# A change to a kernel

A Trainium2 kernel in raw Bass. Each change is traced through the code before it is run; then its result is given, and at the end why.

## The inputs

From the reference program:

~~~python
D_MODEL = 1024
BATCH = 1
SEQ = 256
DEPTH = 2
N_A_LAYERS = DEPTH // 2
N_B_LAYERS = DEPTH - N_A_LAYERS
CONV_WIDTH = 3
D_FF = 2816
N_HEADS = 8
QK_NOPE_DIM = 128
QK_ROPE_DIM = 64
V_HEAD_DIM = 128
Q_LORA_RANK = 512
KV_LORA_RANK = 256
ROPE_THETA = 10000.0
RMS_EPS = 1e-6
Q_BLOCK = 128
DEPTH_2 = 1
GRID_W = 64
CTX_LEN = 256
N_MIXERS = 3
EPS = 1e-6
D_FF_2 = 4 * D_MODEL
N_DIRS = 2
GLA_HEADS = 4
GLA_DK = D_MODEL // 2
GLA_DV = D_MODEL
GLA_HK = GLA_DK // GLA_HEADS
GLA_HV = GLA_DV // GLA_HEADS
GLA_IN = 2 * GLA_DK + 2 * GLA_DV
GLA_GATE_RANK = 16
GLA_TAU = 16.0
GLA_CHUNK = 64
MLSTM_HEADS = 4
MLSTM_INNER = 2 * D_MODEL
MLSTM_HD = MLSTM_INNER // MLSTM_HEADS
MLSTM_QKV_BLOCK = 4
MLSTM_N_BLOCKS = MLSTM_INNER // MLSTM_QKV_BLOCK
MLSTM_CONV = 4
MLSTM_CHUNK = 64
POOL_WINDOWS = (2, 4, 8, 16)
POOL_GROUP = D_MODEL // len(POOL_WINDOWS)
_drawn_inputs = setup_inputs
def setup_inputs(seed=0):
    out = dict(first_inputs(seed))
    for name, value in second_inputs(seed + 1).items():
        if name != "x":
            out[name + "_2"] = value
    return out
def setup_inputs(seed=0):
    import zlib
    import numpy as np
    out = dict(_drawn_inputs(seed))
    spreads = {}
    factors = {'b_mix_norm': 8.0,
     'b_q_norm': 8.0,
     'kv_in_norm': 8.0,
     'kv_norm': 8.0,
     'ffn_norm': 3.268,
     'final_norm': 2.715,
     'ada_b_2': 3.254,
     'norm1_g_2': 6.989,
     'norm2_g_2': 19.681,
     'gla_b_a_2': 6.241,
     'gla_g_head_2': 8.0,
     'final_g_2': 7.732}
    for name, (base, spread) in spreads.items():
        noise = np.random.default_rng([zlib.crc32(name.encode()), seed]).standard_normal(out[name].shape)
        drawn = base * np.exp(spread * noise) if base else spread * noise
        out[name] = jnp.asarray(drawn.astype(out[name].dtype))
    for name, factor in factors.items():
        out[name] = (out[name] * factor).astype(out[name].dtype)
    return out
~~~

## The kernel

This version passes the check below. Parts that the changes do not touch are left out, as marked.

~~~python
from contextlib import ExitStack, contextmanager
import numpy as np
import concourse.bass as bass
from concourse import mybir
F32 = mybir.dt.float32
F32R = mybir.dt.float32r
ALU = mybir.AluOpType
ACT = mybir.ActivationFunctionType
AX = mybir.AxisListType
P = 128
T = 256
D = 1024
DC = D // P
FF = 2816
FC = FF // P
HEADS = 8
HP = HEADS // 2
# ... lines 18 to 35 left out
PHASES = [("mix_in", 3 * DC), ("mix_out", DC), ("up0", 2 * FC), ("down0", 3 * DC), ("dkv", 3), ("dq", 4),
          ("ukv", 4), ("uq", 6), ("attn_out", DC), ("up1", 2 * FC), ("down1", 3 * DC),
          ("ctx_gate", 1), ("ctx_k", 4), ("gate", 1), ("gla_q", 4), ("gla_k", 4), ("gla_v", 8), ("ctx_v", 8),
# ... lines 39 to 41 left out
PHASE_AT = {name: sum(n for _, n in PHASES[:i]) for i, (name, _) in enumerate(PHASES)}
assert PHASE_AT["up0"] % RING == 0 and LEAD == RING - 1
def stream_order():
    after = {}
    for j in range(DC):
        after[LEAD + 3 * j + 2] = [j]
    for u, n in ((PHASE_AT["uq"] + 4, 1), (PHASE_AT["uq"] + 5, 1), (PHASE_AT["attn_out"], 1), (PHASE_AT["attn_out"] + 1, 5)):
        first = sum(len(t) for v, t in after.items() if PHASE_AT["uq"] <= v < u)
        after[u] = list(range(first, first + n))
    late = iter([*range(2 * DC, 3 * DC), *range(4 * DC, 5 * DC)])
    for u, n in ((8, 1), (12, 1), (16, 1), (20, 1), (29, 1), (33, 1), (34, 1), (35, 1), (36, 1), (37, 1), (38, 2), (39, 2),
                 (40, 2)):
        after[PHASE_AT["ctx_gate"] + u] = [next(late) for _ in range(n)]
    for j in range(8):
        after[PHASE_AT["mlp_up"] + LEAD + 4 * j + 3] = [5 * DC + j]
# ... lines 57 to 64 left out
SIDE_TILES = [*range(DC, 2 * DC), *range(3 * DC, 4 * DC)]
SIDE_BEHIND = {PHASE_AT["down0"] + u: s for s, u in enumerate((0, 2, 4, 6, 10, 13, 16, 18))}
SIDE_BEHIND |= {PHASE_AT["down1"] + u: DC + s for s, u in enumerate((1, 2, 4, 5, 11, 12, 14, 15))}
assert sorted([n for kind, n in ORDER if kind == "a"] + SIDE_TILES) == sorted([*range(ADA_TILES), *range(DC)])
HEAD_UNITS, ROTARY_UNITS = (0, 2, 3, 5), (1, 4)
VEC = {}
for _name, _n in [("g_mix0", 8), ("g_ffn0", 8), ("g_kvin", 8), ("g_mix1", 8), ("g_q", 4), ("g_kv", 2),
                  ("g_ffn1", 8), ("g_fin1", 8), ("g_n1", 8), ("g_n2", 8), ("g_fin2", 8), ("g_head", 8),
# ... lines 73 to 122 left out
def program(nc, stream, xT, ctxT, vec, cst, rot, wa2, crow, out):
# ... lines 124 to 126 left out
    with ctx:
# ... lines 128 to 167 left out
        EARLY = 2 * HEADS * T + HEADS * T + HP * T + HEADS * T + 2 * T + 2 * D + 4 * RQ * T + 4 * RK * T + 6 * T + 3 * 3 * P + 24
        stage = ExitStack()
        sb("down_held", 2 * FC * T + 4 * (T + 2) + 8 * T, F32, stage)
        side = sb("side", SIDE * D, F32, stage)
        stage.close()
        stage = ExitStack()
        ohi = sb("ohi", HEADS * T, F32R, stage)
        olo = sb("olo", HEADS * T, F32R, stage)
        qn = sb("qn", HEADS * T, F32, stage)
        qr = sb("qr", HP * T, F32, stage)
        kn = sb("kn", HEADS * T, F32, stage)
# ... lines 179 to 250 left out
        pe_units = ev("pe_units")
# ... lines 252 to 281 left out
        def _(sp):
# ... lines 283 to 320 left out
            for name in ("down0", "down1"):
                first = POS[PHASE_AT[name]] // RING * RING
                with sp.Fori(0, (first - done) // RING) as g:
                    load_group(g * RING + done, g * RING + done - RING)
                done = -(-POS[PHASE_AT[name] + 3 * DC] // RING) * RING
# ... lines 326 to 335 left out
        def _(pool):
            pool.wait_ge(pe_units, PHASE_AT["dkv"])
# ... lines 338 to 344 left out
        def _(pe):
# ... lines 346 to 353 left out
            def slot_of_next_unit():
# ... lines 355 to 357 left out
                if per and u >= PHASE_AT["mlp_down"]:
# ... lines 359 to 362 left out
            def units(n, K, hi, lo, sizes=(BLK,), lag=RING, chunks=None, then=None, after=0, final=None, both=None):
                blk, begin = 0, 0
                if chunks is not None and then is None:
# ... lines 366 to 368 left out
                    for k in range(K):
                        c.take(chunks)
                        for j, slot in enumerate(pair):
# ... lines 372 to 376 left out
                            if k == K - 1:
                                c.sig(last, pe_units)
                    blk, begin = 2 * K, 2
                for j in range(begin, n):
# ... lines 381 to 399 left out
                    c.sig(last, pe_units)
# ... lines 401 to 403 left out
            def looped(times, n, K, hi, lo, sizes=(BLK,), lag=RING, final=None, both=None):
                t = tile[0]
                tiles_per[0] = sum(sizes[j % len(sizes)] for j in range(n)) // K
                with c.loop(times, {"unit": n, pe_units: n}):
                    units(n, K, hi, lo, sizes, lag, final=final, both=both)
                tile[0] = t + times * tiles_per[0]
            def moving(parts, hi, lo, between={}, n_tiles=4, banks=(0, 1, 2, 3)):
                for j, unit in enumerate(parts):
# ... lines 412 to 423 left out
                    c.sig(last, pe_units)
# ... lines 425 to 483 left out
            def query_unit(n):
                slot = slot_of_next_unit()
                for j in range(2):
                    if n == 0:
                        pe.wait_ge(tile_read, tile[0] - 2 * RING + j + 1)
                    elif n in (2, 5):
                        pe.wait_ge(ev("rotary_read"), 4 * (n // 5) + 2 * (j + 1))
                    else:
                        pe.wait_ge(ev("heads_read"), 2 * (n // 2 if n == 1 else n - 2) + j + 1)
                    for k in range(RQ):
                        dst = ps[j][:, 0:T]
                        w = slice(slot * D + (j * RQ + k) * P, slot * D + (j * RQ + k + 1) * P)
                        pe.matmul(dst, whi[:, w], at(chi, k), start=(k == 0), stop=False)
                        pe.matmul(dst, whi[:, w], at(clo, k), start=False, stop=False)
                        last = pe.matmul(dst, wlo[:, w], at(chi, k), start=False, stop=(k == RQ - 1))
                    if j == 0:
                        last.then_inc(ev("query_half"), 1)
                c.sig(last, pe_units)
# ... lines 502 to 535 left out
                o, p0 = ps[4 + hd % 2 * 3], hd % 2 * 3 * P
                pe.matmul(o[:, 0:T], vv[:, hd * P:(hd + 1) * P], pt[:, p0:p0 + T], start=True, stop=False)
                pe.matmul(o[:, P:T], vv[:, D + hd * P:D + (hd + 1) * P], pt[:, p0 + T:p0 + 3 * P], start=False, stop=True)\
                    .then_inc(ev("head_out"), 1)
            pair = []
            def out_chunk(k):
                if k == 0:
                    pair.extend(slot_of_next_unit() for _ in range(2))
                c.take(x_ready)
                for j, slot in enumerate(pair):
                    dst = ps[j][:, 0:T]
                    w = slice(slot * D + k * P, slot * D + (k + 1) * P)
                    pe.matmul(dst, whi[:, w], at(ohi, k), start=(k == 0), stop=False)
                    pe.matmul(dst, whi[:, w], at(olo, k), start=False, stop=False)
                    last = pe.matmul(dst, wlo[:, w], at(ohi, k), start=False, stop=(k == HEADS - 1))
                    if k == HEADS - 1:
                        c.sig(last, pe_units)
            assert tile[0] % RING == 0
            for n in range(3):
                query_unit(n)
            swap(0)
            query_unit(3)
            pe.wait_ge(tile_read, tile[0])
            pe.wait_ge(ev("mask_parts"), 2)
            scores(0)
            scores(1)
            for hd in range(HEADS + 1):
# ... lines 563 to 570 stand in the diff
                    out_chunk(hd - 3)
                if hd < HEADS:
                    turn(hd)
                    if hd + 2 < HEADS:
                        scores(hd + 2)
                if hd >= 1:
                    values(hd - 1)
            out_chunk(6)
            out_chunk(7)
            pe.wait_ge(ev("ctx_summed"), 2)
            stat_of([csq_c[:, 0:T], csq_c[:, T:2 * T]])
            tile[0] += 2
            units(DC - 2, DC, ohi, olo)
            units(4, DC, xhi, xlo, chunks=x_ready, then=stat)
            looped(FC // 2 - 1, 4, DC, xhi, xlo)
            c.take(y_ready, FC - LATE)
            c.n["y_ready"] += LATE
            looped(2, 12, FC, yhi, ylo, (8, 8, 6), final=c.n["y_ready"])
            def gate_logits(n, d):
                i = 2 * n + d
                pe.wait_ge(ev("gate_in"), n + 1)
                pe.wait_ge(ev("gate_weights"), 2)
                if i:
                    pe.wait_ge(ev("gate_bank_read"), (0, 1, 4, 5)[i])
                for b in range(2):
                    last = pe.matmul(ps[5 + b][:, :], t1[:, b * P:(b + 1) * P], wa2r[:, d * 512:(d + 1) * 512],
# ... lines 597 to 698 left out
            def gla_out_chunks(first, last):
# ... lines 700 to 704 left out
                for j, slot in enumerate(three):
# ... lines 706 to 711 left out
                    if last == DC:
                        c.sig(done, pe_units)
# ... lines 714 to 761 left out
            pe.wait_ge(ev("last_square"), 1)
# ... lines 763 to 765 left out
        def _(act):
# ... lines 767 to 769 left out
            def hi(n=1):
                for _ in range(n):
                    u = c.n.get("hi_ready", 0)
                    if u >= UNITS:
                        return
                    s = u % RING
                    pos, step = c.position(u, c.per.get("hi_ready", 0))
                    r = pos % RING
                    assert step % RING == 0
                    landed = 16 * (pos // RING + 1)
                    if step:
                        landed = c.i * (16 * step // RING) + landed
                    act.wait_ge(raw_ready[r], landed)
                    if u >= RING:
                        act.wait_ge(pe_units, c.value(hi_ready, 1 - RING))
                    c.sig(act.activation(whi[:, s * D:(s + 1) * D], raw[:, r * D:(r + 1) * D], ACT.Copy), hi_ready)
# ... lines 786 to 833 left out
            def resid(units_per, gain, gained=None, beside_ctx=False, ahead=0, last_square=None):
                per = {hi_ready: 4 * units_per, tile_read: 4, sq_ready: 8 if gained else 4}
                if gain:
                    per[xhi_ready] = 4
                def four(i):
                    for m in range(4):
                        if not (ahead and i * 4 + m < ahead):
                            hi(units_per)
                        for k in ctx_chunks(beside_ctx, i * 4 + m):
                            c.take(ev("zc_raw"))
                            c.sig(act.activation(at(zhi, k), at(c32, k), ACT.Identity,
                                                 bias=mod[:, 6 * DC + k:6 * DC + k + 1]), ev("zc_hi"))
                        settled()
                        c.take(tile_read)
                        if gain:
                            c.sig(act.activation(at(xhi, i * 4 + m), at(h, i * 4 + m), ACT.Copy,
                                                 scale=vt[:, bass.ds(i * 4 + (VEC[gain][0] + m), 1)]), xhi_ready)
                        if last_square and m == 3 and i == 1:
                            act.wait_ge(ssum_ready, c.value(sq_ready, -1))
                            act.activation(at(sq, 1), at(h, DC - 1), ACT.Square).then_inc(ev(last_square), 1)
                            continue
                        square(h, i * 4 + m, 0 if gained else m)
                        if gained:
                            square(h, i * 4 + m, 1, vt_col(i * 4 + (VEC[gained][0] + m)))
                if ahead or beside_ctx or last_square:
                    four(0)
                    four(1)
                else:
                    with c.loop(2, per) as i:
                        four(i)
# ... lines 864 to 902 left out
            resid(1, "g_ffn0")
# ... lines 904 to 906 left out
            resid(3, "g_kvin")
            hi()
            sqrt_stat(D)
            act.dma_start(c32[:, :], ctxT).then_inc(ev("ctx_loaded"), 16)
            def latent_hi(first, last):
                for k in range(first, last):
                    c.sig(act.activation(at(ohi, k), at(h, k), ACT.Copy, scale=col("g_mix1", k)), xhi_ready)
            hi()
            latent_hi(0, 4)
            latent_hi(4, 8)
            hi()
            c.take(tile_read, 2)
            act.activation(ksq[:, :], kf[:, :], ACT.Square).then_inc(ev("kv_squares"), 1)
            hi(2)
            sqrt_stat(RK * P)
            hi()
            act.wait_ge(ev("kv_normed"), 1)
            act.activation(khi[:, :], kf[:, :], ACT.Copy).then_inc(ev("khi_ready"), 1)
            hi(2)
            c.take(tile_read, 6)
            act.activation(csq[:, :], cf[:, :], ACT.Square).then_inc(ev("q_squares"), 1)
            hi()
            sqrt_stat(RQ * P)
            hi()
            act.wait_ge(ev("q_normed"), 1)
            act.activation(chi[:, :], cf[:, :], ACT.Copy).then_inc(ev("chi_ready"), 1)
            hi()
            act.wait_ge(pe_units, PHASE_AT["uq"])
# ... lines 935 to 944 stand in the diff
                        act.wait_ge(pe_units, PHASE_AT["uq"] + n + 1)
                    act.activation(at(qn, 2 * p + j), ps[j][:, 0:T], ACT.Copy, scale=QK_SCALE)\
                        .then_inc(ev("heads_read"), 1)
            def exps(hd):
                act.wait_ge(ev("negmax"), hd + 1)
                m0 = hd % 3 * 8
                for q in range(2):
                    s0 = hd % 3 * 3 * P + q * P
                    last = act.activation(sm[:, s0:s0 + (q + 1) * P], ps[2 + hd % 2][:, q * P:q * P + (q + 1) * P], ACT.Exp,
                                          bias=mx[:, m0 + q:m0 + 1 + q], accum_out=mx[:, m0 + 4 + q:m0 + 5 + q])
                last.then_inc(ev("exps"), 1)
            def turned_out(hd):
                act.wait_ge(ev("turned"), hd + 1)
                if hd >= 2:
                    act.wait_ge(ev("head_out"), hd - 1)
                act.activation(pt[:, hd % 2 * 3 * P:(hd % 2 + 1) * 3 * P], ps[5 + hd % 2][:, 0:3 * P], ACT.Copy)\
                    .then_inc(ev("turned_read"), 1)
            def head_hi(hd):
                act.wait_ge(ev("head_out"), hd + 1)
                c.sig(act.activation(at(ohi, hd), ps[4 + hd % 2 * 3][:, 0:T], ACT.Copy), xhi_ready)
# ... lines 965 to 971 stand in the diff
            hi()
            act.wait_ge(ev("ctx_loaded"), 16)
            ctx_square(0)
            hi()
            ctx_square(1)
            heads_out(1)
            for half in range(2):
                act.activation(t1[96:GATE_ROWS, half * P:(half + 1) * P], ones[96:GATE_ROWS, :], ACT.Copy)
            act.activation(wa2r[:, :], wa2s[:, :], ACT.Copy, scale=cst_of("all_but_bias")[0:GATE_ROWS, :])\
                .then_inc(ev("gate_weights"), 1)
            hi()
            heads_out(2)
            exps(0)
            exps(1)
            for hd in range(HEADS):
                if hd == 2:
                    heads_out(3)
                turned_out(hd)
                if hd == 0:
                    hi()
                if hd >= 3:
                    head_hi(hd - 1)
                if hd == 5:
                    hi()
                if hd + 2 < HEADS:
                    exps(hd + 2)
                if hd in (1, 2):
                    head_hi(hd - 1)
                if hd == HEADS - 2:
                    act.activation(spare[:, 0:1], ones[:, 0:1], ACT.Sqrt)
            head_hi(HEADS - 1)
# ... lines 1003 to 1006 left out
            resid(1, "g_ffn1", ahead=3)
# ... lines 1008 to 1010 left out
            resid(3, None, "g_fin1", beside_ctx=True)
# ... lines 1012 to 1018 left out
            c.n["pe_units"] = PHASE_AT["ctx_gate"]
            def result(n_units, width=T):
                if n_units:
                    c.take(pe_units, n_units)
# ... lines 1023 to 1131 left out
            def r_out(m):
                c.take(pe_units)
# ... lines 1134 to 1171 left out
            resid(1, None, last_square="n2_square", ahead=1)
            sqrt_columns(D)
            modulated(xhi, 3 * DC)
            c.n["pe_units"] = UNITS - 2 * MC
            with c.loop(2, {hi_ready: 16, pe_units: 16, tile_read: 16, y_f32: 16, yhi_ready: 16}) as i:
# ... lines 1177 to 1180 left out
                for j in range(16):
                    hi()
                    c.take(pe_units)
# ... lines 1184 to 1190 left out
            def mlp_down(first, last=False):
                for m in range(2):
                    hi(4)
                    if last and m == 1:
# ... lines 1195 to 1199 left out
                        act.activation(at(sq, 1), at(h, DC - 1), ACT.Square).then_inc(ev("last_square"), 1)
                        act.wait_ge(ev("last_square"), 1)
# ... lines 1202 to 1210 left out
        def _(dve):
            c = Counts(dve)
            tile = [0]
            def lo(n=1):
                for _ in range(n):
                    u = c.n.get("unit", 0)
                    if u >= UNITS:
                        return
                    w = slice(u % RING * D, (u % RING + 1) * D)
                    pos = c.n.get("slots_done", 0)
                    assert ORDER[pos] == ("w", u)
                    r = slice(pos % RING * D, (pos % RING + 1) * D)
                    c.take(hi_ready)
                    c.sig(dve.tensor_tensor(wlo[:, w], raw[:, r], whi[:, w], ALU.subtract), slots_done)
                    c.n["unit"] = u + 1
# ... lines 1226 to 1228 left out
            def result(n_units, width=T):
                if n_units:
                    c.take(pe_units, n_units)
# ... lines 1232 to 1249 left out
            def clear_sum():
                link(dve.memset(ssum[:, :], 0.0))
# ... lines 1252 to 1292 left out
            def side_dot(s, i, t, of_context):
                landed = 16 * (s // SIDE + 1)
                if i is not None:
                    landed = i * (16 * DC // 2 // SIDE) + landed
                tile_w = side[:, s % SIDE * D:(s % SIDE + 1) * D]
                dve.wait_ge(side_ready[s % SIDE], landed)
                def into(k):
                    return moda[:, k:k + 1] if isinstance(k, int) else moda[:, bass.ds(k, 1)]
                if of_context:
                    c.again(ada_spent)
                    c.sig(dve.scalar_tensor_tensor(out=ada_junk, in0=tile_w, scalar=1.0, in1=cr_ctx, op0=ALU.mult,
                                                   op1=ALU.mult, accum_out=into(t + 48)), ada_spent)
                c.sig(dve.scalar_tensor_tensor(out=tile_w, in0=tile_w, scalar=1.0, in1=cr[:, :], op0=ALU.mult,
                                               op1=ALU.mult, accum_out=into(t)), side_done)
            def dot():
                ada_dot(ORDER[c.n["slots_done"]][1])
            def lo_and_dots(n):
                for _ in range(n):
                    lo()
                    while ORDER[c.n["slots_done"]][0] == "a":
                        dot()
            def ffn_up(conv):
# ... lines 1315 to 1321 left out
                    c.sig(dve.tensor_tensor(at(ylo, k), at(prod, f), at(yhi, k), ALU.subtract), y_ready)
                def steps(i, first):
                    for j in range(4):
                        older = not (first and j == 0)
                        if older:
                            w = i * 12 + (base + 3 * j - 3)
                            tap_one((j - 1) % 4, vt_col(w + 1))
                        c.sig(dve.tensor_tensor(U[:, j * (T + 2) + 2:(j + 1) * (T + 2)], result(1), rstd[:, :],
                                                ALU.mult), tile_read)
                        if older:
                            c.again(seq_dve)
                            c.sig(tap_zero((j - 1) % 4, vt_col(w)), conv_ready)
                            if j % 2 == 0:
                                product(1 - j // 2)
                            elif j > 1 or not first:
                                product_lo(i * 2 + (j // 2 - 1), 1 - j // 2)
                        lo()
                per = {hi_ready: 4, "unit": 4, slots_done: 4, pe_units: 4, tile_read: 4, tap_ready: 4, conv_ready: 4,
                       sil_ready: 2, y_f32: 2, yhi_ready: 2, y_ready: 2, seq_dve: 4}
                steps(0, True)
                with c.loop(FC // 2 - 1, per) as i:
                    steps(i + 1, False)
                w = base + 3 * (2 * FC - 1)
                tap_one(3, vt_col(w + 1))
                c.again(seq_dve)
                c.sig(tap_zero(3, vt_col(w)), conv_ready)
# ... lines 1348 to 1354 stand in the diff
                squares = 8 if gained else 4
                per = {hi_ready: n, "unit": n, slots_done: n, pe_units: n, tile_read: 4, sq_ready: squares,
                       ssum_ready: squares}
                if gain:
                    per |= {xhi_ready: 4, x_ready: 4}
                if ada_from is not None:
                    per |= {side_done: len(ada_ms)}
                    if ada_ctx:
                        per |= {ada_spent: 4}
                def four(i):
                    def dots(m):
                        for k, behind in enumerate(ada_ms if ada_from is not None else ()):
                            if behind == m:
                                s = SIDE_TILES.index(ada_from) + k
                                if isinstance(i, int):
                                    side_dot(s + i * len(ada_ms), None, ada_from + k + i * len(ada_ms), ada_ctx)
                                else:
                                    side_dot(s, i, i * len(ada_ms) + (ada_from + k), ada_ctx)
                    def finish(m):
                        if gain:
                            split_lo(i * 4 + m, vt_col(i * 4 + (VEC[gain][0] + m)))
                            add_square(m)
                        elif gained:
                            add_square(0)
                            add_square(1, 1)
                        else:
                            add_square(m)
                    for m in range(4):
                        last = last_early and i == 1 and m == 3
                        if m == 3 and not last:
# ... lines 1385 to 1390 stand in the diff
                            c.sig(dve.scalar_tensor_tensor(out=at(c32, k), in0=at(c32, k),
                                                           scalar=gmod[:, 2 * DC + k:2 * DC + k + 1],
                                                           in1=rstd_c[:, :], op0=ALU.mult, op1=ALU.mult), ev("zc_raw"))
                        r, hm = result(units_per), at(h, i * 4 + m)
                        if gate is None:
                            ins = dve.tensor_tensor(hm, r, hm, ALU.add)
                        else:
                            ins = dve.scalar_tensor_tensor(out=hm, in0=r, scalar=mod[:, bass.ds(i * 4 + (gate + m), 1)],
                                                           in1=hm, op0=ALU.mult, op1=ALU.add)
                        c.sig(ins, tile_read)
                        if m < 3:
                            dots(m)
                        if last:
# ... lines 1404 to 1410 stand in the diff
                            for k in ctx_chunks(beside_ctx, i * 4 + m):
                                c.take(ev("zc_hi"))
                                c.sig(dve.scalar_tensor_tensor(out=at(zlo, k), in0=at(c32, k),
                                                               scalar=mod[:, 6 * DC + k:6 * DC + k + 1],
                                                               in1=at(zhi, k), op0=ALU.add, op1=ALU.subtract),
                                      ev("zc_lo"))
                            continue
                        if m:
# ... lines 1419 to 1425 stand in the diff
                    four(1)
                else:
                    with c.loop(2, per) as i:
                        four(i)
            dve.memset(U[:, :], 0.0).then_inc(ev("pads"), 1)
            dve.memset(spare[:, :], 1.0).then_inc(ev("spare_set"), 1)
            dve.wait_ge(ev("gains"), 16)
            for k in range(DC):
                if k % 4 == 0:
                    dve.wait_ge(ev(f"x_loaded{k // 4}"), 16)
                split_lo(k, col("g_mix0", k))
                if k == 3:
                    lo()
            lo()
            dve.wait_ge(ev("x_squares"), 2)
            for width, n in ((4 * T, 1), (2 * T, 2)):
                dve.tensor_tensor(x_sq[:, 0:width], x_sq[:, 0:width], x_sq[:, width:2 * width], ALU.add)\
                    .then_inc(ev("x_sums"), 1)
                dve.wait_ge(ev("x_sums"), n)
            dve.wait_ge(ev("tables"), 16)
            lo(2)
            reciprocal_root(rstd)
            dve.wait_ge(ev("pads"), 1)
            for i in range(2):
                def split_lo_of(j):
                    c.take(yhi_ready)
                    c.sig(dve.tensor_tensor(at(ylo, i * 4 + j), at(prod, j % 2), at(yhi, i * 4 + j), ALU.subtract),
                          y_ready)
                for j in range(4):
                    c.sig(dve.tensor_tensor(at(sil, 0), result(1), rstd[:, :], ALU.mult), tile_read)
                    if i or j:
                        lo()
                    if j:
                        split_lo_of(j - 1)
                    c.sig(dve.tensor_tensor(at(sil, 1), result(1), rstd[:, :], ALU.mult), tile_read)
                    c.again(tile_read)
                    c.sig(dve.tensor_tensor(U[:, j * (T + 2) + 2:(j + 1) * (T + 2)], at(sil, 0), at(sil, 1), ALU.mult),
                          u_ready)
                    lo()
                    w = i * 12 + (VEC["conv_mix"][0] + 3 * j)
                    tap_one(j, vt_col(w + 1))
                    c.sig(dve.tensor_tensor(at(prod, j % 2), result(1), rstd[:, :], ALU.mult), tile_read)
                    c.again(seq_dve)
                    link(tap_zero(j, vt_col(w)))
                    c.again(tile_read)
                    c.sig(dve.tensor_tensor(at(prod, j % 2), at(prod, j % 2), at(cv, j), ALU.mult), y_f32)
                    lo()
                    if not (i or j):
                        dve.wait_ge(ev("c_ready"), 1)
                    ada_dot(i * 4 + j, None, of_tokens=False)
                split_lo_of(3)
            resid(1, "g_ffn0")
# ... lines 1478 to 1484 stand in the diff
                    c.take(xhi_ready)
                    c.sig(dve.scalar_tensor_tensor(out=at(olo, k), in0=at(h, k), scalar=col("g_mix1", k),
                                                   in1=at(ohi, k), op0=ALU.mult, op1=ALU.subtract), x_ready)
            def latent_out(dst):
# ... lines 1489 to 1500 stand in the diff
            tile[0] += 1
            c.sig(dve.tensor_tensor(at(rt, 2), at(rt, 0), rot_of("cos_k"), ALU.mult), tile_read)
            latent_out(at(cf, 0))
            latent_out(at(cf, 1))
            lo()
            reciprocal_root(rk)
            for k in range(RK):
                last = dve.scalar_tensor_tensor(out=at(kf, k), in0=at(kf, k), scalar=col("g_kv", k), in1=rk[:, :],
                                                op0=ALU.mult, op1=ALU.mult)
            last.then_inc(ev("kv_normed"), 1)
            latent_out(at(cf, 2))
            dve.wait_ge(ev("khi_ready"), 1)
            dve.tensor_tensor(klo[:, :], kf[:, :], khi[:, :], ALU.subtract).then_inc(ev("kv_latent"), 1)
            lo()
            latent_out(at(cf, 3))
            lo(2)
            dve.wait_ge(ev("key_zeros"), 2)
            dve.wait_ge(ev("key_swapped"), 1)
            for half in range(2):
                rows = slice(half * P // 2, (half + 1) * P // 2)
                dve.tensor_tensor(kr[rows, half * T:(half + 1) * T], rt[rows, 2 * T:3 * T], ps[7][rows, 0:T], ALU.add)\
                    .then_inc(ev("key_sums"), 1)
            def keys(u):
                for m in range(4):
                    c.sig(dve.tensor_copy(at(kn, 4 * u + m), result(m == 0)), tile_read)
            keys(0)
            lo()
            reciprocal_root(rq)
            keys(1)
            for k in range(RQ):
                last = dve.scalar_tensor_tensor(out=at(cf, k), in0=at(cf, k), scalar=col("g_q", k), in1=rq[:, :],
                                                op0=ALU.mult, op1=ALU.mult)
# ... lines 1533 to 1539 left out
            def rotary_products(g):
                n = ROTARY_UNITS[g]
                for j in range(2):
                    if j == 0:
                        dve.wait_ge(ev("query_half"), n + 1)
                    else:
                        dve.wait_ge(pe_units, PHASE_AT["uq"] + n + 1)
                    for k, name in ((0, "sin_q"), (2, "cos_q")):
                        dve.tensor_tensor(at(rt, j + k), ps[j][:, 0:T], rot_of(name), ALU.mult)\
                            .then_inc(ev("rotary_read"), 1)
            def rotary_sums(g):
                dve.wait_ge(ev("swapped"), g + 1)
                dve.wait_ge(ev("rotary_read"), 4 * (g + 1))
                dve.tensor_tensor(qr[:, 2 * g * T:2 * (g + 1) * T], rt[:, 2 * T:4 * T], ps[4][:, 0:2 * T], ALU.add)\
                    .then_inc(ev("queries"), 1)
            def maxima(hd):
                m0, bank = hd % 3 * 8, ps[2 + hd % 2]
                dve.wait_ge(ev("scores"), hd + 1)
                dve.tensor_reduce(mx[:, m0:m0 + 1], bank[:, 0:P], AX.X, ALU.max, negate=True)
                dve.tensor_reduce(mx[:, m0 + 1:m0 + 2], bank[:, P:3 * P], AX.X, ALU.max, negate=True)\
                    .then_inc(ev("negmax"), 1)
            def weigh(hd):
                s0, m0 = hd % 3 * 3 * P, hd % 3 * 8
                dve.wait_ge(ev("exps"), hd + 1)
                link(dve.reciprocal(mx[:, m0 + 6:m0 + 8], mx[:, m0 + 4:m0 + 6]))
                dve.tensor_scalar(sm[:, s0:s0 + P], sm[:, s0:s0 + P], mx[:, m0 + 6:m0 + 7], None, ALU.mult)
                dve.tensor_scalar(sm[:, s0 + P:s0 + 3 * P], sm[:, s0 + P:s0 + 3 * P], mx[:, m0 + 7:m0 + 8], None,
                                  ALU.mult).then_inc(ev("weights"), 1)
            def head_lo(hd):
                c.take(xhi_ready)
                c.sig(dve.tensor_tensor(at(olo, hd), ps[4 + hd % 2 * 3][:, 0:T], at(ohi, hd), ALU.subtract), x_ready)
            def ctx_sum(n):
                width = D >> n
                dve.wait_ge(ev("ctx_squares") if n == 0 else ev("ctx_summed"), 2 if n == 0 else n)
                dve.tensor_tensor(csq_c[:, 0:width], csq_c[:, 0:width], csq_c[:, width:2 * width], ALU.add)\
                    .then_inc(ev("ctx_summed"), 1)
            lo()
            rotary_products(0)
# ... lines 1578 to 1621 stand in the diff
            ffn_up("conv1")
            resid(3, None, gained=True, ada_from=3 * DC, ada_ctx=False, beside_ctx=True, ada_ms=(0, 0, 1, 1))
            def modulated(src, g0, s0, lo_dst, units_after=(), factor=rstd[:, :]):
                for k in range(DC + 2):
                    if k < DC:
                        c.sig(dve.scalar_tensor_tensor(out=at(a32, k), in0=at(src, k), scalar=gmod[:, g0 + k:g0 + k + 1],
                                                       in1=factor, op0=ALU.mult, op1=ALU.mult), a_ready)
                    if k >= 2:
                        c.take(xhi_ready)
                        c.sig(dve.scalar_tensor_tensor(out=at(lo_dst, k - 2), in0=at(a32, k - 2),
                                                       scalar=mod[:, s0 + k - 2:s0 + k - 1],
                                                       in1=at(xhi if lo_dst is xlo else zhi, k - 2), op0=ALU.add,
                                                       op1=ALU.subtract), x_ready)
                    if k in units_after:
                        lo()
            def by_head(t, w=T):
                return t[:, :].rearrange("p (m t) -> p m t", t=w)
            def softplus(n, d):
                i = 2 * n + d
                dve.wait_ge(ev("gate_ln"), i + 1)
                dve.tensor_tensor(zm[d][:, :], zm[d][:, :], za[d][:, :], ALU.add).then_inc(ev("softplus"), 1)
            def ctx_keys(d):
                dve.wait_ge(ev("gate_bank_read"), 3 + d)
                dve.wait_ge(tile_read, ctx_keys_at)
                dve.tensor_tensor((ck if d else kt)[:, :], ck[:, :], za[d][:, :], ALU.mult).then_inc(ev("ctx_keys"), 1)
            def decayed(d, units_between):
# ... lines 1648 to 1660 left out
                lo_and_dots(units_between)
# ... lines 1662 to 1691 left out
            for n in range(3):
                lo_and_dots(1)
# ... lines 1694 to 1699 left out
            for n in range(2):
                lo_and_dots(1)
                final_norm(6 + n)
            lo_and_dots(3)
            ctx_keys(0)
            lo_and_dots(2)
            ctx_keys(1)
            lo_and_dots(3)
            softplus(1, 0)
            softplus(1, 1)
            for n in range(3):
                lo_and_dots(1)
            lo_and_dots(1)
# ... lines 1713 to 1738 left out
                if hd + 1 < GH:
                    head_product(hd + 1)
                for vc in range(2):
                    k = 2 * hd + vc
                    c.take(yhi_ready)
                    c.sig(dve.tensor_tensor(at(zlo, k), at(rsil, k), at(zhi, k), ALU.subtract), y_ready)
            r_tiles = c.n["tile_read"] + 1 + 2 + 1 + GH + GH + 4 + 4
            lo_and_dots(1)
            decayed(1, 1)
            lo_and_dots(9)
            gla_mask(0)
            lo_and_dots(1)
            gla_mask(1)
            lo_and_dots(1)
            gla_mask(2)
            head_product(0)
            lo_and_dots(1)
            lo()
            gla_mask(3)
            c.n["pe_units"] = PHASE_AT["gla_out"]
            tiles_here = 1 + 2 + 1 + GH + GH + 4 + 4 + DC
            tile[0] += tiles_here
            c.n["tile_read"] += tiles_here
            for hd in range(GH):
                head_norm(hd)
            c.again(slots_done)
# ... lines 1765 to 1771 stand in the diff
                            y_ready: 16}) as i:
                def inner_lo(j):
                    c.take(yhi_ready)
                    c.sig(dve.tensor_tensor(at(mlo, i * 16 + j), at(ms, j % 4), at(mhi, i * 16 + j), ALU.subtract),
                          y_ready)
                for j in range(16):
                    c.take(tile_read)
                    c.sig(dve.tensor_tensor(at(ms, j % 4), at(mr, j % 4), at(mr, j % 4), ALU.mult), y_f32)
                    if j % 4:
                        inner_lo(j - 1)
                    lo()
                    if j % 4 == 3:
                        inner_lo(j)
                        ada_dot(5 * DC + j // 4, i * 4 + (5 * DC + j // 4))
            c.again(slots_done)
            mod_of(5 * DC, 6 * DC, 0, 0, None)
            c.n["pe_units"] += MC
            clear_sum()
            def mlp_down(first, last=False):
                for m in range(2):
                    lo(4)
                    c.take(pe_units, 4)
                    hm = at(h, first + m)
                    for half in range(2):
                        ins = dve.scalar_tensor_tensor(out=hm, in0=ps[m][:, half * T:(half + 1) * T],
                                                       scalar=mod[:, 5 * DC + first + m:5 * DC + first + m + 1]
# ... lines 1798 to 1804 left out
            with c.loop(DC // 2 - 1, {hi_ready: 8, "unit": 8, slots_done: 8, pe_units: 8, tile_read: 2, sq_ready: 2,
# ... lines 1806 to 1829 left out
def lay_out(a):
# ... lines 1831 to 1835 left out
    ukv = a["w_ukv"].reshape(256, HEADS, 2, P)
    uq = a["b_w_uq"][0].reshape(512, HEADS, 192)
# ... lines 1838 to 1858 left out
    stream = np.stack([weights[n] if kind == "w" else ada[n] for kind, n in [*ORDER, *(("a", t) for t in SIDE_TILES)]])
# ... lines 1860 to 1904 left out
~~~

## The check

Each version is built for the chip and then run in the instruction-level simulator with its race detector on. The run must end, and the outputs must be finite and agree with the reference within bounds. A version can fail by a data race, a semaphore race, a deadlock, NaN or inf, wrong values, a read of memory that it has not written, or a refusal by the build. The simulator fills memory that was never written with NaN and refuses most reads of bytes that still belong to an earlier tile.

## Change 1, to the kernel above

~~~diff
--- before.py
+++ after.py
@@ -563,8 +563,8 @@
                 if hd == 0:
                     query_unit(4)
                 elif hd == 1:
+                    query_unit(5)
                     swap(1)
-                    query_unit(5)
                 elif hd >= 3:
                     if hd == 3:
                         pe.wait_ge(ev("heads_read"), HEADS)
@@ -935,10 +935,9 @@
             for n in range(2):
                 for tk in range(2):
                     act.activation(vv[:, tk * D + n * 512:tk * D + (n + 1) * 512], ps[VALUE_BANKS[2 * n + tk]][:, :], ACT.Copy)                        .then_inc(tile_read, 1)
-            hi()
-            def heads_out(p):
+            def heads_out(p, js=(0, 1)):
                 n = HEAD_UNITS[p]
-                for j in range(2):
+                for j in js:
                     if j == 0:
                         act.wait_ge(ev("query_half"), n + 1)
                     else:
@@ -965,7 +964,9 @@
             def ctx_square(b):
                 half = slice(b * D, (b + 1) * D)
                 act.activation(csq_c[:, half], c32[:, half], ACT.Square).then_inc(ev("ctx_squares"), 1)
-            heads_out(0)
+            heads_out(0, (0,))
+            hi()
+            heads_out(0, (1,))
             act.wait_ge(ev("tables_late"), 32)
             act.activation(eye_r[:, :], ident, ACT.Copy).then_inc(ev("mask_parts"), 1)
             act.activation(mask_r[:, :], rot_of("mask_s"), ACT.Copy).then_inc(ev("mask_parts"), 1)
@@ -1348,7 +1349,7 @@
                 product(1)
                 product_lo(FC - 1, 1)
             def resid(units_per, gain, gate=None, gained=False, ada_from=None, ada_ctx=True, beside_ctx=False, ada_ms=(0, 1, 2, 3),
-                      ahead=0, last_square=False, last_early=False):
+                      ahead=(), last_square=False, last_early=False):
                 if not ahead:
                     clear_sum()
                 n = 4 * units_per
@@ -1385,6 +1386,7 @@
                             dots(3)
                         if last:
                             lo()
+                            dots(3)
                         elif units_per > 1:
                             lo(units_per)
                         for k in ctx_chunks(beside_ctx, i * 4 + m):
@@ -1404,7 +1406,6 @@
                             lo()
                             finish(m)
                             lo()
-                            dots(m)
                             continue
                         if units_per > 1:
                             finish(m)
@@ -1419,7 +1420,7 @@
                             finish(m - 1)
                         if m == 3 and not (last_square and i == 1):
                             finish(3)
-                        if not (ahead and i * 4 + m < ahead):
+                        if not (ahead and i * 4 + m in ahead):
                             lo()
                 if ahead or beside_ctx or last_square or last_early:
                     four(0)
@@ -1478,7 +1479,6 @@
             reciprocal_root(rstd)
             ffn_up("conv0")
             resid(3, "g_kvin", ada_from=DC, last_early=True)
-            lo()
             reciprocal_root(rstd)
             def latent_lo(first, last):
                 for k in range(first, last):
@@ -1489,12 +1489,12 @@
                 c.sig(dve.tensor_tensor(dst, result(1), rstd[:, :], ALU.mult), tile_read)
             latent_out(at(kf, 0))
             lo()
-            latent_lo(0, 4)
+            latent_lo(0, 6)
+            lo()
+            latent_lo(6, 8)
             latent_out(at(kf, 1))
-            latent_lo(4, 8)
-            lo()
             latent_out(at(rt, 0))
-            lo()
+            lo(2)
             dve.wait_ge(ev("tables_late"), 32)
             c.again(tile_read)
             dve.tensor_tensor(at(rt, 3), at(rt, 0), rot_of("sin_k"), ALU.mult).then_inc(ev("key_products"), 1)
@@ -1578,44 +1578,44 @@
             lo()
             rotary_sums(0)
             dot()
+            ctx_sum(0)
+            ctx_sum(1)
             maxima(0)
             lo_and_dots(1)
             maxima(1)
             weigh(0)
+            rotary_products(1)
             weigh(1)
-            rotary_products(1)
-            lo_and_dots(1)
+            lo()
             maxima(2)
+            dot()
+            weigh(2)
             rotary_sums(1)
-            weigh(2)
+            lo()
             maxima(3)
-            lo()
             dot()
             head_lo(0)
             for hd in range(3, HEADS):
                 weigh(hd)
                 if hd + 1 < HEADS:
                     maxima(hd + 1)
+                    dot()
                 head_lo(hd - 2)
-                if hd < HEADS - 1:
-                    dot()
-            lo()
-            head_lo(HEADS - 2)
-            ctx_sum(0)
-            head_lo(HEADS - 1)
-            ctx_sum(1)
-            c.n["pe_units"] = PHASE_AT["attn_out"]
-            clear_sum()
             dve.wait_ge(ev("gate_weights"), 1)
             dve.tensor_tensor(wa2r[64:GATE_ROWS, :], wa2s[64:GATE_ROWS, :], wa2r[64:GATE_ROWS, :], ALU.subtract)\
                 .then_inc(ev("gate_weights"), 1)
+            head_lo(HEADS - 2)
+            lo()
+            head_lo(HEADS - 1)
+            c.n["pe_units"] = PHASE_AT["attn_out"]
+            clear_sum()
             lo()
             reciprocal_root(rstd_c)
-            lo(2)
+            lo()
             c.again(ada_spent)
             c.again(side_done)
             mod_of(6 * DC, 8 * DC, 2, 7 * DC, "g_n1")
-            resid(1, "g_ffn1", ahead=3)
+            resid(1, "g_ffn1", ahead=(0, 2))
             reciprocal_root(rstd)
             pads = U[:, :].rearrange("p (j t) -> p j t", t=T + 2)[:, :, 0:2]
             link(dve.memset(pads, 0.0))
@@ -1765,7 +1765,7 @@
             c.again(side_done)
             mod_of(2 * DC, 5 * DC, 1, 4 * DC, "g_n2")
             clear_sum()
-            resid(1, None, gate=2 * DC, ahead=1, last_square=True)
+            resid(1, None, gate=2 * DC, ahead=(0,), last_square=True)
             reciprocal_columns()
             modulated(h, DC, 3 * DC, xlo, factor=RSTD)
             with c.loop(2, {hi_ready: 16, "unit": 16, slots_done: 20, tile_read: 16, y_f32: 16, yhi_ready: 16,
~~~

### Trace

1. Hunks in order.
- PE at `hd == 1`: `query_unit(5)` moves before `swap(1)` (ps[0], ps[1], ps[4]; `rotary_read`, `swapped`).
- ACT: one `hi()` moves between the two halves of `heads_out(0)`; `heads_out` gains `js` (`query_half`, `heads_read`).
- DVE `resid`: `ahead` becomes a tuple; the last `dots(3)` under `last_early` moves before the result (side slots, `side_done`).
- After down0: one `lo()` is removed, the others and `latent_lo` are regrouped (`olo`, `kf`, `rt`).
- Attention on DVE: `ctx_sum` earlier, `rotary_products(1)` before `weigh(1)`, `rotary_sums(1)` after `weigh(2)`, dots and `lo` shifted, the `wa2r` subtract earlier, `lo(2)` cut to `lo()`.
- Two calls take `ahead=(0, 2)` and `ahead=(0,)`.

2. Ring size. `assert step % RING == 0` with loops of `{hi_ready: 4}`, together with `LEAD == RING - 1` and the stream order, fits RING = 4. Then `hi(u)` waits for PE unit u-4, `lo(u)` waits for `hi(u)`, and a raw position p can be loaded only after position p-4 is spent on DVE.

3. Does `dots(3)` in the last trip deadlock? At i = 1, m = 3 the tile is s = 7, loaded behind down0+18. By then DVE has done 25 `lo` for down0 beyond its lead, so the stream is past unit 18, and tiles 3 to 6 are spent. `if m == 3 and not last` and `if m < 3` keep it from running twice. The accumulator goes to `moda`, read much later behind `c.again(side_done)`. Closed.

4. Latent part. Write D0..D2 for dkv and q0..q3 for dq. The sequence through mix and up leaves DVE three units ahead, so at `latent_out(at(kf, 0))` D0, D1 and D2 are split. Old: lo, kf0, lo, latent_lo 0-3, kf1, latent_lo 4-7, lo, rt0, lo: four `lo`. New: kf0, lo, 0-5, lo, 6-7, kf1, rt0, `lo(2)`: four. Unit q0 needs `hi(q0)`, q1 needs D0 done, q2 D1, q3 D2; all precede. ACT issues `hi`, `hi`, `latent_hi` 0-7, `hi`, and only then takes two `tile_read`, so `latent_lo(6, 8)` before kf1 makes no cycle. ACT's `hi(2)` for q3 and the next unit needs q0 finished, which needs all eight `latent_lo`, earlier on DVE. `c.again(tile_read)` still stands between rt0 and its reader. Closed.

5. ACT `hi()` move. Counting from D, this `hi` is Q3 (uq+3), matched by DVE's `lo()` before `rotary_products(0)`. Now it follows `query_half >= 1`. PE's first half of Q0 needs Q0's split and `chi`/`clo`, all before `lo(Q3)` on DVE, so nothing waits backward. The second half waits `pe_units` for Q0, as before. The number of `heads_read` increments and their order are unchanged.

6. Stream order in attention. `after` gives Q4, a, Q5, a, A0, a, A1, five a, A2 and so on. New DVE: `lo` Q4, `dot`, `lo_and_dots(1)` takes Q5 and a, `lo` A0, `dot`, `lo` A1, `dot`, then dots at hd = 3, 4, 5, 6: five after A1. The assert `ORDER[pos] == ("w", u)` holds. Number the positions Q4 = 0, a = 1, Q5 = 2, a = 3, A0 = 4, a = 5, A1 = 6. `hi(A1)` needs position 2, that is `lo(Q5)`, done after `maxima(0)`. `hi(A2)` at position 12 needs position 8, the dot at hd = 3; ACT reaches it at hd = 5. No cycle.

7. `ctx_sum` earlier: does ACT reach `ctx_square(1)` without DVE? Before it come `heads_out(0)`, the mask copies, `hi(Q4)` and `hi(Q5)`. `hi(Q5)` needs Q1 done, which needs `heads_read` 1 and 2 from `heads_out(0)`, and raw position -2, already spent. None needs later DVE work. `csq_c` must hold its squares until the sum in either order, and PE still waits `ctx_summed` 2. Closed.

8. PE and DVE around `swap(1)`. `query_unit(5)` waits `rotary_read` 6 and 8; `rotary_products(1)` needs only unit 4, issued at hd = 0. Unit 4 needs `heads_read` 5 and 6, from `heads_out(2)` before `exps(0)`. Q5's split precedes. DVE then runs `weigh(1)` after `exps(1)`, and `maxima(2)` after `scores(2)`, which follows `turn(0)`. `weigh(2)` needs `exps(2)`, behind `turned_out(0)` and `hi(A1)`; both are served. `rotary_sums(1)` then meets `swap(1)`, before `turn(1)` on PE. No cycle.

9. Did `weigh(2)` formerly carry the order of `rotary_sums(1)` to PE? Before, weights = 3 implied `queries` = 2, so `scores(4)` could have leaned on it. `values(0)` writes ps[4], which `rotary_sums(1)` reads, and it comes before `turn(2)`. In the old order only weights = 2 precedes it, so it had to carry its own wait; that wait line is left out. The instruction it waits for also writes `qr`, and `scores(4)` follows `values(0)`. For `rt`, `rotary_sums(0)` waits `swapped` 1 before `rotary_products(1)` overwrites, so PE has finished its read. After unit 0, banks ps[0] and ps[1] are handed over behind `rotary_read` or `heads_read`. The Trainium skill states that TensorE matmuls start and complete in program order. Closed on this reasoning.

10. Tail. The `gate_weights` wait for 1 is met by ACT before `exps(0)`; both inputs start at partition 64. `lo(A2)` between `head_lo(6)` and `head_lo(7)` needs `hi(A2)` (hd = 5). Later `lo` is A3 and A4, where A5 was included before. In `resid`, `ahead=(0, 2)` gives six `lo` against five: 3+6 = 9, before 4+5 = 9. A5 is split after result m = 1 and needed at m = 5; A6 at m = 3, needed at m = 6. `hi(A5)` needs A1, done. ACT's `ahead=3` counts are unchanged. Raw for up1's second unit needs `lo(A5)`, given at m = 1. Both tuples are truthy, so `clear_sum` is still skipped, and `(0,)` equals the old `< 1`.

11. Weighing. Counts of `hi`, `lo` and dots balance, and the new waits point backward along each queue. The riskiest move is `rotary_sums(1)` after `weigh(2)`; the ps[4] handover ahead of `values(0)` orders it. The forecast is that the check passes, with the left-out `swap` and `values` lines as the remaining doubt.

Verdict before the run: it passes the check (chance of passing: 86 in 100).

### Result

The version passed the check.

## Why change 1 passed

A near version read memory that it had not written, or went out of bounds:

~~~text
RuntimeError: Attempt to read data for sbuf tensor side (id: 39) accessed memory that's potentially conflicting with
  - ksq (line 126, 
~~~

From that version to this one:

~~~diff
--- before.py
+++ after.py
@@ -1387,4 +1387,5 @@
                         if last:
                             lo()
+                            dots(3)
                         elif units_per > 1:
                             lo(units_per)
@@ -1501,5 +1502,4 @@
             c.sig(dve.tensor_tensor(at(rt, 2), at(rt, 0), rot_of("cos_k"), ALU.mult), tile_read)
             latent_out(at(cf, 0))
-            side_dot(SIDE_TILES.index(2 * DC - 1), None, 2 * DC - 1, True)
             latent_out(at(cf, 1))
             lo()
~~~

The move that the near version gets wrong is the last `side_dot` of the `down0` `resid`. `side` is allocated in a stage that `stage.close()` ends, and the next stage, which begins with `ohi`, reuses its bytes for later tenants. ACT writes one of the later tenants in `act.activation(ksq[:, :], kf[:, :], ACT.Square)`, behind `c.take(tile_read, 2)` for the two `kf` tiles. So the `side` read of tile 7, whose slot `ksq` overlaps, must come before the second `kf` signal.

The line that keeps this is `dots(3)` after `lo()` in `if last:`. It puts tile 7 before the last `down0` result, hence before both `latent_out(at(kf, ...))` on the DVE queue, which the Trainium skill calls strict FIFO. The unchanged kernel was protected by `dots(m)` at the end of that branch, also before them.

The near version lacks `dots(3)` there and instead issues `side_dot(SIDE_TILES.index(2 * DC - 1), ...)` after `latent_out(at(cf, 0))`. Both `kf` signals have fired by then, and nothing holds ACT's `ksq` write back. The message names that pair: a read of `side` in bytes that may conflict with `ksq`. The rule, reading a buffer before its successor is written, comes from the code's stages and the message.

The other moves keep the counts of `lo`, `hi` and dots equal.

On a chip. No chip run of this version is shown, and a pass in the simulator leaves that open.

The trace in hindsight. The forecast was right, but the place where the near version broke was not examined. Step 3 tested `dots(3)` for deadlock, a double run and the `moda` reader, never for the reuse of `side`'s bytes by `ksq`.

False in step 3: "DVE has done 25 `lo` for down0 beyond its lead". Within `resid` it is 12 + 9 + 1 = 22; 25 is the total with the lead of 3. The finding about tile 7 survives.

Steps 4, 6, 7, 8 and 10 recount correctly. Step 9 rested on the left-out lines of `swap` and `values`; the pass settles, for the simulator, that the `ps[4]` handover holds. Step 2's ring size of 4 was inferred from printed asserts.

To carry over. To carry over: when a read of a staged buffer moves in a kernel whose stages reuse SBUF, find, on every engine, the first write by the next stage's tenants that lie on that buffer's bytes, and check that the semaphore gating that write is signalled after the moved read.
